# A change to a kernel

A Trainium2 kernel in raw Bass. Each change is traced through the code before it is run; then its result is given, and at the end why.

## The inputs

From the reference program:

~~~python
D_MODEL = 1024
BATCH = 1
SEQ = 512
DEPTH = 1
MIX_WIDTH = D_MODEL
N_BRANCH = 3
CONV_A_K = 3
CONF_K = 31
CHUNK = 128
SGU_HEADS = 8
SGU_HEAD_DIM = MIX_WIDTH // SGU_HEADS
D_FF = 4 * D_MODEL
EPS = 1e-6
IN_COLS = 3 * MIX_WIDTH + 2 * MIX_WIDTH + 2 * MIX_WIDTH + N_BRANCH * D_MODEL
SPLITS = tuple(int(s) for s in np.cumsum([MIX_WIDTH] * 7 + [D_MODEL] * 2))
kernel_name = "hybrid_conv_sgu_gated_block"
_drawn_inputs = setup_inputs
def setup_inputs(seed: int = 0) -> dict:
    key = jax.random.key(seed)
    ks = jax.random.split(key, 24)
    n = jax.random.normal
    f32 = jnp.float32
    def gain(k, shape):
        return 1.0 + 0.05 * n(k, shape, f32)
    return {
        "x": n(ks[0], (BATCH, SEQ, D_MODEL), f32),
        "norm_mix_pre": gain(ks[1], (DEPTH, D_MODEL)),
        "norm_mix_post": gain(ks[2], (DEPTH, D_MODEL)),
        "norm_ffn_pre": gain(ks[3], (DEPTH, D_MODEL)),
        "norm_ffn_post": gain(ks[4], (DEPTH, D_MODEL)),
        "w_in": n(ks[5], (DEPTH, D_MODEL, IN_COLS), f32) * D_MODEL ** -0.5,
        "conv_a_w": n(ks[6], (DEPTH, CONV_A_K, MIX_WIDTH), f32) * CONV_A_K ** -0.5,
        "conf_dw_w": n(ks[7], (DEPTH, CONF_K, MIX_WIDTH), f32) * CONF_K ** -0.5,
        "conf_dw_b": 0.02 * n(ks[8], (DEPTH, MIX_WIDTH), f32),
        "conf_ln_g": gain(ks[9], (DEPTH, MIX_WIDTH)),
        "conf_ln_b": 0.02 * n(ks[10], (DEPTH, MIX_WIDTH), f32),
        "sgu_ln_g": gain(ks[11], (DEPTH, MIX_WIDTH)),
        "sgu_ln_b": 0.02 * n(ks[12], (DEPTH, MIX_WIDTH), f32),
        "sgu_ws": n(ks[13], (DEPTH, SGU_HEADS, CHUNK, CHUNK), f32) * CHUNK ** -0.5,
        "sgu_b": 1.0 + 0.1 * n(ks[14], (DEPTH, SGU_HEADS, CHUNK), f32),
        "w_branch": n(ks[15], (DEPTH, N_BRANCH, MIX_WIDTH, D_MODEL), f32) * MIX_WIDTH ** -0.5,
        "w_out": n(ks[16], (DEPTH, D_MODEL, D_MODEL), f32) * D_MODEL ** -0.5,
        "w_ff1": n(ks[17], (DEPTH, D_MODEL, D_FF), f32) * D_MODEL ** -0.5,
        "w_ff2": n(ks[18], (DEPTH, D_FF, D_MODEL), f32) * D_FF ** -0.5,
    }
def setup_inputs(seed=0):
    import zlib
    import numpy as np
    out = dict(_drawn_inputs(seed))
    spreads = {}
    factors = {'conf_dw_b': 4.471,
     'conf_ln_g': 2.931,
     'conf_ln_b': 8.0,
     'sgu_ln_g': 4.687,
     'sgu_ln_b': 8.0}
    for name, (base, spread) in spreads.items():
        noise = np.random.default_rng([zlib.crc32(name.encode()), seed]).standard_normal(out[name].shape)
        drawn = base * np.exp(spread * noise) if base else spread * noise
        out[name] = __import__('jax').numpy.asarray(drawn.astype(out[name].dtype))
    for name, factor in factors.items():
        out[name] = (out[name] * factor).astype(out[name].dtype)
    return out
~~~

## The kernel

This version passes the check below. Parts that the changes do not touch are left out, as marked.

~~~python
from contextlib import ExitStack
import concourse.bass as bass
from concourse import mybir
F32 = mybir.dt.float32
F32R = mybir.dt.float32r
ALU = mybir.AluOpType
ACT = mybir.ActivationFunctionType
P = 128
D = 1024
SEQ = 512
KT = D // P
CH = SEQ // P
HALF = D // 2
CONV_A = 3
CONF_K = 31
PAD = CONF_K - 1
QUARTERS = 4
EPS = 1e-6
ROOT_D = 32
assert ROOT_D ** 2 == D
RING = 4
RAW = 2
WARM, WARM_AGAIN = 20, 6
V_BLOCKS = ((0, 0), (0, 1), (0, 2), (1, 0), (1, 1), (1, 2), (0, 3), (1, 3), (2, 0), (2, 1), (2, 2), (2, 3),
            (3, 0), (3, 1), (3, 2), (3, 3))
V_TURNS = {(0, 1): 1, (1, 2): 2, (2, 1): 3}
COL_A = 0
COL_CONF = COL_A + CONV_A
COL_CONF_B = COL_CONF + CONF_K
COL_LN_G = COL_CONF_B + 1
COL_LN_B = COL_LN_G + 1
COL_SGU_G = COL_LN_B + 1
COL_SGU_B = COL_SGU_G + 1
COLS = COL_SGU_B + 1
ROW_MIX_PRE, ROW_MIX_POST, ROW_FFN_PRE, ROW_FFN_POST = range(4)
U_V = 0
U_MIX = U_V + 2 * CH
PER_TILE = 6
U_GATE = U_MIX + PER_TILE * KT
U_OUT = U_GATE + 3 * 2 * KT
U_FF = U_OUT + KT
HALF_T = SEQ // 2
UP, DOWN = 0, 1
ORDER = ((1, 2, 5, 3, 6, 7, 4), (5, 1, 2, 3, 6, 7, 4))
PER_BLOCK = 2 * len(ORDER[UP])
PER_QUARTER = 2 * PER_BLOCK
UNITS = U_FF + QUARTERS * PER_QUARTER
BLOCK_UNITS = KT
SET_OF = {1: "11", 2: "12", 4: "22", 5: "22-21", 3: "21+12-11-22", 6: "21-22-11", 7: "11-21"}
X_DONE = {"11": 4, "12": 4, "22": 7, "22-21": 8, "21+12-11-22": 9, "21-22-11": 10, "11-21": 11}
H_ORDER = ("22", "22-21", "11", "12", "21+12-11-22", "21-22-11", "11-21")
H_SLOT = {"22": 4, "22-21": 0, "11-21": 0, "11": 1, "21-22-11": 1, "12": 2, "21+12-11-22": 3}
LOADED = {1: (0, 0), 2: (1, 0), 3: (1, 1), 5: (0, 0)}
ADDED = {5: (0, 1), 6: (1, 1), 4: (1, 0), 7: (0, 1)}
SLOTS = 10
def slot_of(f, product):
    return {1: 0, 2: 2, 3: 6, 7: 6}.get(product, 8 if f == DOWN else 4)
def ff_unit(q, f, product, h):
    return U_FF + q * PER_QUARTER + f * PER_BLOCK + 2 * ORDER[f].index(product) + h
def piece_of(u):
    q, n = divmod(u - U_FF, PER_QUARTER)
    f, n = divmod(n, PER_BLOCK)
    return q, f, ORDER[f][n // 2], n % 2
def stands_alone(u):
    return piece_of(u)[:3] == (QUARTERS - 1, DOWN, 7)
def is_loaded(u):
    return piece_of(u)[2] in LOADED or stands_alone(u)
def by_dma(u):
    return piece_of(u)[2] in (5, 6, 4) or stands_alone(u)
def ff_slot(u):
    _, f, product, h = piece_of(u)
    return (4 if stands_alone(u) else slot_of(f, product)) + h
def earlier_in_slot(u):
    return [v for v in range(U_FF, u) if ff_slot(v) == ff_slot(u)]
def ff_loads(u):
    many = sum(is_loaded(v) for v in earlier_in_slot(u))
    return 16 * (U_FF // RAW + 2 * many + 1 if ff_slot(u) < RAW else many + 1)
def side_loads(q, f):
    return 16 * (U_FF // RAW + 2 * (2 * q + f) + 2)
def sums_beside(q, f, h):
    return 2 * (2 * q + f) + h + 1
def sums_in_slot(u):
    return 16 * (sum(by_dma(v) for v in earlier_in_slot(u)) + 1)
def source(u, added=False):
    q, f, product, h = piece_of(u)
    k_half, n_half = (ADDED if added else LOADED)[3 if not added and stands_alone(u) else product]
    if f == DOWN:
        k_half = 1 - k_half
    at = 2 * (2 * k_half + n_half) if f == UP else CH * n_half + 2 * k_half
    return U_FF + (2 * q + f) * BLOCK_UNITS + at + h
def up_bank(q, product):
    return 4 if product == 2 else 2 * (q % 2) if product in (1, 6, 7, 4) else 2 - 2 * (q % 2)
def down_bank(q, product):
    return 6 if product == 2 else up_bank(q, product)
ON_TOP_OF = {6: 1, 7: 6, 4: 7, 3: 5}
ADDS = {1: (1, 0, 1), 2: (1, 0, 1), 5: (0, 1, -1), 3: (1, 1, -1), 6: (1, 1, -1), 7: (0, 1, -1), 4: (0, 0, 1)}
FIRST_SUMS = tuple((0, product) for product in (5, 1, 3, 4))
def is_read(q, product):
    return product != 2 or q == QUARTERS - 1
def sums_after(q, product, t):
    earlier = sum(2 * is_read(p, n) for p in range(q) for n in ORDER[DOWN])
    for n in ORDER[DOWN]:
        if n == product:
            return earlier + t + 1
        earlier += 2 * is_read(q, n)
SOURCE = {"22": "22", "11": "11", "12": "12", "22-21": "22", "11-21": "21", "21-22-11": "11",
          "21+12-11-22": "12"}
FINAL = (2, 3, 0, 1)
ADDED_ROWS = (2, 3)
SQUARES = ((2, 0), (3, 0), (2, 1), (3, 1), (0, 1), (1, 1), (0, 0), (1, 0))
LAST_PRODUCT = {(1, 0): 2, (1, 1): 6, (0, 1): 7, (0, 0): 4}
TAPS_OWN = (4, 4, 3, 4)
TAPS_NEXT = (3, 3)
N_OWN, N_NEXT = sum(TAPS_OWN), sum(TAPS_NEXT)
N_LATE = CONF_K - 1 - N_OWN - N_NEXT
BLOCKS = ((0, 0), (1, 0), (2, 0), (0, 1), (1, 1), (2, 1), (3, 0), (3, 1))
BLOCK_PIECES = ([(n, piece) for n in range(2) for piece in range(CH - 1)] +
                [(n, CH - 1) for n in range(2)] +
                [(n, piece) for n in range(2, len(BLOCKS)) for piece in range(CH)])
class Count:
    def __init__(self, first, i=None, per=0):
        self.first, self.i, self.per = first, i, per
    def plus(self, n):
        return Count(self.first + n, self.i, self.per)
    def times(self, n, more=0):
        here = n * self.first + more
        return here if self.i is None else self.i * (n * self.per) + here
    @property
    def ring(self):
        return self.first % RING
    @property
    def raw(self):
        return self.first % RAW
    def loads(self):
        here = 16 * (self.first // RAW + 1)
        return here if self.i is None else self.i * (16 * self.per // RAW) + here
def build(nc, x_d, units_d, cols_d, rows_d, ws_d, bs_d, out_d):
    kept_d = nc.dram_tensor("mixed_kept", (SEQ, D), F32, kind="Internal").ap()
    with ExitStack() as ctx:
        place = {}
        def sb(name, shape, dt=F32):
            place[name] = -(-nc.sbuf_base // 32) * 32
            return ctx.enter_context(nc.sbuf_tensor(name, shape, dt))
        def over(name, shape, first, skip=0, dt=F32):
            return nc.alloc_sbuf_tensor_at(name, shape, dt, offset=place[first] + 4 * skip)
        def sem(name):
            return ctx.enter_context(nc.semaphore(name))
        raw = sb("raw", [P, RAW, D])
        w_hi = sb("w_hi", [P, RING, D], F32R)
        w_lo = sb("w_lo", [P, RING, D], F32R)
        b_hi = sb("b_hi", [P, KT, SEQ], F32R)
        b_lo = sb("b_lo", [P, KT, SEQ], F32R)
        a_hi = sb("a_hi", [P, KT, SEQ], F32R)
        a_lo = sb("a_lo", [P, KT, SEQ], F32R)
        c_hi = sb("c_hi", [P, KT, SEQ], F32R)
        c_lo = sb("c_lo", [P, KT, SEQ], F32R)
        wide = sb("wide", [P, CH * D])
        by_token = wide[:, :].rearrange("p (c n) -> p c n", c=CH)
        merged = wide[:, :].rearrange("p (k t) -> p k t", k=KT)
        glu = sb("glu", [P, KT, PAD + SEQ])
        glu_flat = glu[:, :, :].rearrange("p k t -> p (k t)")
        row = [glu_flat[:, n * D:(n + 1) * D] for n in range(3)]
        weighted = glu_flat[:, 3 * D:4 * D]
        nrm = glu_flat[:, 0:KT * SEQ].rearrange("p (k t) -> p k t", k=KT)
        conf_flat = sb("conf", [P, KT * SEQ])
        conf = conf_flat[:, :].rearrange("p (k t) -> p k t", k=KT)
        resid = conf_flat[:, :].rearrange("p (c n) -> p c n", c=CH)
        v_tile = sb("v_tile", [P, CH, P])
        room = sb("room", [P, 6 * P])
        ws_raw = sb("ws_raw", [P, 2, P])
        bs_row = sb("bs_row", [P, 2, P])
        prod = sb("prod", [P, CONV_A - 1 + SEQ])
        duo = sb("duo", [P, 2, SEQ])
        th, h_copy = duo[:, 0, :], duo[:, 1, :]
        y_a = sb("y_a", [P, SEQ])
        u_act = sb("u_act", [P, SEQ])
        y_s = sb("y_s", [P, SEQ])
# ... lines 178 to 189 left out
        ps = ctx.enter_context(nc.psum_tensor("ps", [P, 8, 512], F32))
# ... lines 191 to 194 left out
        def set_over(name, first, skip=0, many=4):
            return over(name, [P, many, CH, HALF_T], first, skip * D, dt=F32R)
# ... lines 197 to 208 left out
        def plain(name, first, skip=0):
            return over(name, [P, CH, HALF_T], first, skip * D)
# ... lines 211 to 213 left out
        h_of = {"22": plain("h22", "duo"), "21": plain("h21", "y_a"), "11": plain("h11", "conf", 0),
                "12": plain("h12", "conf", 1)}
        back = over("back", [P, CH, D], "b_hi")
        end = over("end", [P, 4, D], "b_lo")
        end_row = end[:, 0, :]
# ... lines 219 to 264 left out
        merged_ready = sem("merged_ready")
        merged_hi = sem("merged_hi")
        merged_lo = sem("merged_lo")
        chan_sum = sem("chan_sum")
        stat_done = sem("stat_done")
        centred = sem("centred")
        squared = sem("squared")
        sq_sum = sem("sq_sum")
        var_step = sem("var_step")
        conf_rstd = sem("conf_rstd")
        scaled = sem("scaled")
        affine = sem("affine")
        silu_th = sem("silu_th")
        silu = sem("silu")
        y_c_hi = sem("y_c_hi")
        y_c_lo = sem("y_c_lo")
        block_done = sem("block_done")
        mixed_in = sem("mixed_in")
        x_copied = sem("x_copied")
        x_hi_ready = sem("x_hi_ready")
        x_lo_ready = sem("x_lo_ready")
        x_diff = sem("x_diff")
        mixed_kept = [sem(f"mixed_kept{n}") for n in range(CH)]
        back_loaded = sem("back_loaded")
        end_row_loaded = sem("end_row_loaded")
        kept = sem("kept")
        joined = sem("joined")
        rectified = sem("rectified")
        hidden = sem("hidden")
        hidden_diff = sem("hidden_diff")
        set_hi_ready = sem("set_hi_ready")
        set_lo_ready = sem("set_lo_ready")
        tile_done = sem("tile_done")
        mlp_sum = sem("mlp_sum")
        out_weighted = sem("out_weighted")
        end_root = sem("end_root")
        end_rstd = sem("end_rstd")
        out_ready = sem("out_ready")
        out_stored = sem("out_stored")
        out_added = sem("out_added")
        out_scaled = sem("out_scaled")
        def block_whole(engine, c, half, before, first_unit):
            if c < CH - 1:
                engine.wait_ge(block_done, before + BLOCKS.index((c, half)) + 1)
            else:
                engine.wait_ge(unit_done, first_unit + CH * (half + 1))
        block = ctx.enter_context(nc.Block())
        @block.sync
        def _(sp):
            def load(unit, slot):
                sp.dma_start(raw[:, slot, :], units_d[unit]).then_inc(raw_loaded[slot], 16)
            def x_load(c):
                sp.dma_start(resid[:, c, :], x_d[c * P:(c + 1) * P, :]).then_inc(x_loaded[c], 16)
            x_load(0)
            sp.dma_start(row[0], rows_d[ROW_MIX_PRE:ROW_MIX_PRE + 1, :].to_broadcast([P, D])
                         ).then_inc(rows_loaded, 16)
            for slot in range(RAW):
                load(slot, slot)
            x_load(1)
            for slot in range(RAW):
                sp.wait_ge(w_lo_ready, slot + 1)
                load(RAW + slot, slot)
                x_load(2 + slot)
            sp.dma_start(cols[:, :, :], cols_d).then_inc(cols_loaded, 16)
            with sp.Fori(2, U_FF // RAW) as i:
                for slot in range(RAW):
                    sp.wait_ge(w_lo_ready, i * RAW + (slot - RAW + 1))
                    load(i * RAW + slot, slot)
            def ff_load(q, f, product):
                for h in range(2):
                    u = ff_unit(q, f, product, h)
                    slot = ff_slot(u)
                    if earlier_in_slot(u) and slot < RAW:
                        sp.wait_ge(summed, sums_beside(q, f, h) - 2)
                    elif earlier_in_slot(u):
                        sp.wait_ge(w_lo_ready, earlier_in_slot(u)[-1] + 1)
                    elif slot < 2:
                        sp.wait_ge(w_lo_ready, u - RAW + 1)
                    elif slot < 4:
                        sp.wait_ge(spatial_done, KT)
                        sp.wait_ge(a_step, 3 * KT)
                        sp.wait_ge(s_step, 3 * KT)
                    elif slot < 6:
                        sp.wait_ge(y_c_lo, KT)
                    elif slot < 8:
                        sp.wait_ge(mixed_in, 4 * CH)
                    else:
                        sp.wait_ge(mixed_kept[CH - 2 + h], 16)
                        sp.wait_ge(sumsq_ready, 4 * CH)
                    sp.dma_start(slots[slot], units_d[source(u)]).then_inc(raw_loaded[slot], 16)
            def side_load(q, f):
                for h in range(2):
                    sp.wait_ge(w_lo_ready, ff_unit(q, f, 1, h) + 1)
                    sp.dma_start(slots[h], units_d[source(ff_unit(q, f, 7, h), added=True)]
                                 ).then_inc(raw_loaded[h], 16)
            ff_load(0, UP, 1)
            ff_load(0, UP, 2)
            ff_load(0, UP, 5)
            for c in range(CH):
                if c == CH - 1:
                    ff_load(0, UP, 3)
                sp.wait_ge(mixed_in, 4 * c + 4)
                kept = out_d if c in ADDED_ROWS else kept_d
                sp.dma_start(kept[c * P:(c + 1) * P, :], resid[:, c, :]).then_inc(mixed_kept[c], 16)
            side_load(0, UP)
            def behind_sums(q, f, product):
                u = ff_unit(q, f, product, 1)
                sp.wait_ge(raw_added[ff_slot(u)], sums_in_slot(u))
            for q in range(QUARTERS):
                if q == 1:
                    behind_sums(0, DOWN, 6)
                if q:
                    for product in (5, 1, 2, 3):
                        if (q, product) == (1, 2):
                            behind_sums(0, DOWN, 4)
                        ff_load(q, UP, product)
                    side_load(q, UP)
                for product in (5, 1, 2, 3):
                    if q == 0 and product == 5:
                        behind_sums(0, UP, 6)
                    elif q == 0 and product == 1:
                        behind_sums(0, DOWN, 5)
                    ff_load(q, DOWN, product)
                if q < QUARTERS - 1:
                    side_load(q, DOWN)
                else:
                    ff_load(q, DOWN, 7)
            sp.wait_ge(unit_done, ff_unit(QUARTERS - 1, UP, 4, 1) + 1)
            for c in range(CH):
                sp.wait_ge(mixed_kept[c], 16)
            sp.dma_start(end_row, rows_d[ROW_FFN_POST:ROW_FFN_POST + 1, :].to_broadcast([P, D])
                         ).then_inc(end_row_loaded, 16)
            sp.dma_start(back[:, 0:2, :], kept_d[0:2 * P, :].rearrange("(c p) n -> p c n", p=P)
                         ).then_inc(back_loaded, 16)
            for n, c in enumerate(FINAL):
                if c in ADDED_ROWS:
                    continue
                for half in range(2):
                    sp.wait_ge(out_ready, 2 * (n - len(ADDED_ROWS)) + half + 1)
                    w = slice(half * HALF, (half + 1) * HALF)
                    sp.dma_start(out_d[c * P:(c + 1) * P, w], by_token[:, c, w]).then_inc(out_stored, 16)
            sp.wait_ge(out_stored, 16 * 2 * (CH - len(ADDED_ROWS)))
            sp.wait_ge(out_added, 16 * len(ADDED_ROWS))
        @block.gpsimd
        def _(pool):
            nc.gpsimd.memset(power[:, :], -0.5).then_inc(consts_ready, 1)
            nc.gpsimd.memset(ident[:, :], 0.0).then_inc(consts_ready, 1)
            nc.gpsimd.memset(mean_of[:, :], 1.0 / D).then_inc(consts_ready, 1)
            nc.gpsimd.memset(ones[:, :].bitcast(F32), 1.0).then_inc(consts_ready, 1)
            pool.wait_ge(consts_ready, 4)
            nc.gpsimd.affine_select(out=ident[:, :], in_=ident[:, :], compare_op=ALU.not_equal,
                                    fill=1.0, base=0, pattern=[[-1, P]],
                                    channel_multiplier=1).then_inc(consts_ready, 1)
            steps = 0
            def inverse_rms(n, column, second=None):
                nonlocal steps
                pool.wait_ge(sumsq_ready, max(column, second or 0) + 1)
                other = 0.0 if second is None else sumsq[:, second:second + 1]
                nc.gpsimd.tensor_scalar(meansq[:, n:n + 1], sumsq[:, column:column + 1], other, EPS,
                                        ALU.add, ALU.add).then_inc(meansq_step, 1)
                steps += 1
                pool.wait_ge(meansq_step, steps)
                nc.gpsimd.tensor_tensor(rstd[:, n:n + 1], meansq[:, n:n + 1], power[:, 0:1],
                                        ALU.pow).then_inc(rstd_ready, 1)
            for c in range(CH):
                inverse_rms(c, c)
            def load_spatial(j, slot):
                pool.dma_start(ws_raw[:, slot, :], ws_d[j]).then_inc(spatial_loaded[slot], 16)
                pool.dma_start(bs_row[:, slot, :],
                               bs_d[j:j + 1, :].to_broadcast([P, P])).then_inc(spatial_loaded[slot], 16)
            def mask_spatial(slot, loads):
                pool.wait_ge(spatial_loaded[slot], loads)
                nc.gpsimd.affine_select(out=ws_raw[:, slot, :], in_=ws_raw[:, slot, :],
                                        compare_op=ALU.is_ge, fill=0.0, base=0, pattern=[[1, P]],
                                        channel_multiplier=-1).then_inc(ws_masked, 1)
            for j in range(2):
                load_spatial(j, j)
            pool.wait_ge(bn_ready, 3 * CH)
            nc.gpsimd.tensor_scalar(v_rstd[:, 0, :], mv[:, :, 1], 1.0, EPS, ALU.mult,
                                    ALU.add).then_inc(v_rstd_ready, 1)
            pool.wait_ge(v_rstd_ready, 1)
            nc.gpsimd.tensor_tensor(v_rstd[:, 1, :], v_rstd[:, 0, :], power[:, :],
                                    ALU.pow).then_inc(v_rstd_ready, 1)
            for j in range(KT):
                if j >= 2:
                    pool.wait_ge(s_step, 3 * (j - 1))
                    load_spatial(j, j % 2)
                mask_spatial(j % 2, 32 * (j // 2 + 1))
            for j in range(KT):
                pool.wait_ge(conf_tap, KT * (N_OWN + N_NEXT) + N_LATE * (j + 1))
                if j == 0:
                    pool.wait_ge(s_step, 3 * KT)
                    nc.gpsimd.tensor_copy(u_act[:, :], conf[:, j, :]).then_inc(chan_sum, 1)
                else:
                    pool.wait_ge(chan_sum, j)
                    nc.gpsimd.tensor_tensor(u_act[:, :], u_act[:, :], conf[:, j, :],
                                            ALU.add).then_inc(chan_sum, 1)
            for j in range(1, KT):
                pool.wait_ge(squared, j + 1)
                if j > 1:
                    pool.wait_ge(sq_sum, j - 1)
                nc.gpsimd.tensor_tensor(nrm[:, 0, :], nrm[:, 0, :], nrm[:, j, :],
                                        ALU.add).then_inc(sq_sum, 1)
            def add_block(q, f, product, halves=(0, 1)):
                for h in halves:
                    u = ff_unit(q, f, product, h)
                    slot = ff_slot(u)
                    if is_loaded(u):
                        pool.wait_ge(raw_loaded[slot], ff_loads(u))
                    else:
                        pool.wait_ge(w_lo_ready, earlier_in_slot(u)[-1] + 1)
                    pool.dma_start(slots[slot], units_d[source(u, added=True)],
                                   accum_op=ALU.add).then_inc(raw_added[slot], 16)
            for c in range(CH):
                if c == CH - 1:
                    add_block(0, UP, 5)
                inverse_rms(CH + 2 * c, CH + 3 * c, CH + 3 * c + 1)
                inverse_rms(CH + 2 * c + 1, CH + 3 * c + 2)
            for q in range(QUARTERS):
                add_block(q, UP, 6)
                if q:
                    add_block(q, UP, 4)
                else:
                    for h in range(2):
                        add_block(0, UP, 4, (h,))
                        add_block(0, DOWN, 5, (h,))
                if q == QUARTERS - 1:
                    add_block(q, DOWN, 7)
                add_block(q, DOWN, 6)
                if q < QUARTERS - 1:
                    add_block(q + 1, UP, 5)
                add_block(q, DOWN, 4)
                if q < QUARTERS - 1:
                    add_block(q + 1, DOWN, 5)
            for n, c in enumerate(FINAL):
                if n == len(ADDED_ROWS):
                    for m, added in enumerate(ADDED_ROWS):
                        pool.wait_ge(out_scaled, m + 1)
                        pool.wait_ge(mixed_kept[added], 16)
                        pool.dma_start(out_d[added * P:(added + 1) * P, :], by_token[:, added, :],
                                       accum_op=ALU.add).then_inc(out_added, 16)
                first = min(SQUARES.index((c, half)) for half in range(2))
                pool.wait_ge(sumsq_ready, 4 * CH + first + 1)
                nc.gpsimd.tensor_scalar(meansq[:, 3 * CH + n:3 * CH + n + 1],
                                        sumsq[:, 4 * CH + first:4 * CH + first + 1], EPS, 0.0,
                                        ALU.add, ALU.add).then_inc(meansq_step, 1)
        @block.scalar
        def _(act):
            def copy_hi(dst, src, scale=1.0):
                return nc.scalar.activation(dst, src, ACT.Copy, scale=scale)
            def split_hi(u, into=None, free=True):
                act.wait_ge(raw_loaded[u.raw], u.loads())
                if free and u.first >= RING:
                    act.wait_ge(unit_done, u.times(1, 1 - RING))
                copy_hi(w_hi[:, u.ring, :] if into is None else into,
                        raw[:, u.raw, :]).then_inc(w_hi_ready, 1)
            def ff_hi(u, into=None, free=True):
                slot = ff_slot(u)
                q, f, product, h = piece_of(u)
                if by_dma(u):
                    act.wait_ge(raw_added[slot], sums_in_slot(u))
                elif product == 7:
                    act.wait_ge(summed, sums_beside(q, f, h))
                else:
                    act.wait_ge(raw_loaded[slot], ff_loads(u))
                if free:
                    act.wait_ge(unit_done, u + 1 - RING)
                copy_hi(w_hi[:, u % RING, :] if into is None else into, slots[slot]).then_inc(w_hi_ready, 1)
            def after(u):
                act.wait_ge(unit_done, u.times(1, 1))
            def sum_squares(n, src, dump):
                nc.scalar.activation(dump, src, ACT.Square, scale=1 / ROOT_D,
                                     accum_out=sumsq[:, n:n + 1]).then_inc(sumsq_ready, 1)
            def turned_hi(n, c, dst, banks):
                for g in range(2):
                    act.wait_ge(turned, 2 * n + g + 1)
                    copy_hi(dst[:, 4 * g:4 * g + 4, c * P:(c + 1) * P],
                            ps[:, banks + g, :].rearrange("p (k t) -> p k t", k=4)
                            ).then_inc(act_hi_ready, 1)
            for c in range(CH):
                act.wait_ge(x_loaded[c], 16)
                sum_squares(c, resid[:, c, :].rearrange("p (b n) -> p b n", b=2),
                            ps[:, 2 * c:2 * c + 2, :])
                if c == 0:
                    split_hi(Count(0))
                elif c < CH - 1:
                    split_hi(Count(c + 1))
                    turned_hi(c, c, a_hi, 2 * c)
                if c == 0:
                    turned_hi(0, 0, a_hi, 0)
                    split_hi(Count(1))
            turned_hi(CH - 1, CH - 1, a_hi, 2 * (CH - 1))
            for n in range(2 * CH):
                u = Count(U_V + n)
                after(u)
                if n % CH == CH - 1:
                    half = n // CH
                    for c in range(CH):
                        nc.scalar.activation(by_token[:, c, half * HALF:(half + 1) * HALF],
                                             ps[:, half * CH + c, :],
                                             ACT.Gelu_apprx_tanh).then_inc(v_ready, 1)
                split_hi(u.plus(RING))
            def mix_tile(u, j, b):
                tile = j.times(1)
# ... lines 569 to 615 left out
            def gate(u, n, b):
                after(u)
                if n.first >= 2:
                    act.wait_ge(gated, n.times(1, -1))
                nc.scalar.activation(duo[:, b, :], ps[:, 2 * b, :], ACT.Tanh,
                                     scale=0.5).then_inc(gate_ready, 1)
                split_hi(u.plus(RING))
            def behind_branch(u):
                after(u.plus(1))
                split_hi(u.plus(1 + RING))
# ... lines 626 to 670 left out
            def first_ff(units):
                for n in units:
                    act.wait_ge(unit_done, U_OUT + n + 1)
                    ff_hi(U_FF + n, free=False)
            def part(c):
                return slice(c % 2 * P, (c % 2 + 1) * P)
            def x_turned(c):
# ... lines 678 to 690 left out
                if c >= 2:
                    if c == 2:
                        act.wait_ge(block_done, len(BLOCKS) - 2)
                    if c == 3:
                        act.wait_ge(unit_done, U_FF)
                    act.wait_ge(x_diff, c - 1)
                    copy_hi(xs_hi["22-21"][:, :, part(c)], x_of["22-21"][:, :, part(c)]).then_inc(x_hi_ready, 1)
            def x_difference_hi(name, done):
                act.wait_ge(x_diff, done)
                copy_hi(xs_hi[name], x_of[name][:, :, :]).then_inc(x_hi_ready, 1)
# ... lines 701 to 716 left out
            def done(q, f, product, h):
                act.wait_ge(unit_done, ff_unit(q, f, product, h) + 1)
            def split_behind(q, f, product, h):
                u = ff_unit(q, f, product, h) + RING
                if u < UNITS:
                    ff_hi(u)
            def keep(q, product, name, h=None):
                bank = up_bank(q, product)
                if h is None:
                    dst, src = h_of[name][:, :, :], ps[:, bank:bank + 2, :]
                    src = src.rearrange("p b (e t) -> p (b e) t", e=2)
                else:
                    dst = h_of[name][:, 2 * h:2 * h + 2, :]
                    src = ps[:, bank + h, :].rearrange("p (e t) -> p e t", e=2)
                nc.scalar.activation(dst, src, ACT.Copy).then_inc(kept, 1)
            def rectify(q, n, name, sign):
                h = h_of[name][:, :, :]
                nc.scalar.activation(h, h, ACT.Relu, scale=sign).then_inc(rectified, 1)
                act.wait_ge(rectified, 4 * q + n)
                nc.scalar.activation(h, h, ACT.Square).then_inc(hidden, 1)
            def set_hi(q, name):
                copy_hi(hs_hi[name], h_of[SOURCE[name]][:, :, :]).then_inc(set_hi_ready, 1)
            for q in range(QUARTERS):
                done(q, UP, 1, 0)
                if q:
                    act.wait_ge(set_lo_ready, len(H_ORDER) * q)
                keep(q, 1, "22", 0)
                split_behind(q, UP, 1, 0)
# ... lines 745 to 804 left out
                set_hi(q, "12")
                for product in ORDER[DOWN]:
                    for h in range(2):
                        if ff_unit(q, DOWN, product, h) + RING < UNITS:
                            done(q, DOWN, product, 1)
                            split_behind(q, DOWN, product, h)
                    if product == 5:
                        act.wait_ge(hidden_diff, 4 * q + 4)
# ... lines 813 to 816 left out
                    if q == QUARTERS - 1 and product == 7:
                        act.wait_ge(out_weighted, 4)
                        act.wait_ge(sumsq_ready, 4 * CH + 4)
                        for n, c in enumerate(ADDED_ROWS):
                            act.wait_ge(end_rstd, n + 1)
                            nc.scalar.activation(by_token[:, c, :], last_weighted[c], ACT.Copy,
# ... lines 823 to 838 left out
        def _(dve):
            def lo(dst, src, hi, scale=None):
                if scale is None:
                    return nc.vector.tensor_tensor(dst, src, hi, ALU.subtract)
                return nc.vector.scalar_tensor_tensor(out=dst, in0=src, scalar=scale, in1=hi,
                                                      op0=ALU.mult, op1=ALU.subtract)
            def split_lo(u, into=None, hi=None):
                dve.wait_ge(w_hi_ready, u.times(1, 1))
                lo(w_lo[:, u.ring, :] if into is None else into, raw[:, u.raw, :],
                   w_hi[:, u.ring, :] if hi is None else hi).then_inc(w_lo_ready, 1)
            def ff_lo(u, into=None, hi=None):
                dve.wait_ge(w_hi_ready, u + 1)
                lo(w_lo[:, u % RING, :] if into is None else into, slots[ff_slot(u)],
                   w_hi[:, u % RING, :] if hi is None else hi).then_inc(w_lo_ready, 1)
            def after(u):
                dve.wait_ge(unit_done, u.times(1, 1))
            def turned_lo(n, c, hi, dst, banks):
                for g in range(2):
                    dve.wait_ge(act_hi_ready, 2 * n + g + 1)
                    lo(dst[:, 4 * g:4 * g + 4, c * P:(c + 1) * P],
                       ps[:, banks + g, :].rearrange("p (k t) -> p k t", k=4),
                       hi[:, 4 * g:4 * g + 4, c * P:(c + 1) * P]).then_inc(act_lo_ready, 1)
# ... lines 861 to 875 left out
            def statistics(half):
                for c in range(CH):
                    dve.wait_ge(v_ready, half * CH + c + 1)
                    nc.vector.bn_stats(bn[:, c, half, :],
                                       by_token[:, c, half * HALF:(half + 1) * HALF]).then_inc(bn_ready, 1)
# ... lines 881 to 897 left out
            def conf_taps(tile, first, many, before):
                for n in range(many):
                    k = first + n
                    if not (isinstance(before(n), int) and before(n) == 0):
                        dve.wait_ge(conf_tap, before(n))
                    nc.vector.scalar_tensor_tensor(
                        out=conf[:, tile, :], in0=glu[:, tile, k:k + SEQ],
                        scalar=cols[:, tile, COL_CONF + k:COL_CONF + k + 1], in1=conf[:, tile, :],
                        op0=ALU.mult, op1=ALU.add).then_inc(conf_tap, 1)
# ... lines 907 to 910 left out
                def taps_own(step):
                    nonlocal own
                    done = own
                    own += TAPS_OWN[step]
                    conf_taps(tile, 1 + done, TAPS_OWN[step],
                              lambda n: j.times(N_OWN + N_NEXT, done + n))
                def taps_next(step):
                    nonlocal late
                    if first:
                        return
                    done = late
                    late += TAPS_NEXT[step]
                    conf_taps(j.times(1, -1), 1 + N_OWN + done, TAPS_NEXT[step],
                              lambda n: j.times(N_OWN + N_NEXT, done + n - N_NEXT))
# ... lines 925 to 1055 left out
            def part(c):
                return slice(c % 2 * P, (c % 2 + 1) * P)
            def x_lo(name, done, at=slice(0, HALF_T)):
                dve.wait_ge(x_hi_ready, done)
                lo(xs_lo[name][:, :, at], x_of[name][:, :, at], xs_hi[name][:, :, at]).then_inc(x_lo_ready, 1)
# ... lines 1061 to 1104 left out
            def minus(dst, first, second):
                return nc.vector.scalar_tensor_tensor(out=dst[:, :, :], in0=first[:, :, :], scalar=-1.0,
                                                      in1=second[:, :, :], op0=ALU.mult, op1=ALU.subtract)
            def done(q, f, product, h):
                dve.wait_ge(unit_done, ff_unit(q, f, product, h) + 1)
            def split_behind(q, f, product, h):
                u = ff_unit(q, f, product, h) + RING
                if u < UNITS:
                    ff_lo(u)
            def sum_beside(q, f, h):
                slot = slots[slot_of(f, 7) + h]
                dve.wait_ge(raw_loaded[h], side_loads(q, f))
                dve.wait_ge(w_lo_ready, ff_unit(q, f, 3, h) + 1)
                nc.vector.tensor_tensor(slot, slot, slots[h], ALU.add).then_inc(summed, 1)
            def join(q, product, name, h=None):
                bank = up_bank(q, product)
                if h is None:
                    at, src = h_of[name][:, :, :], ps[:, bank:bank + 2, :].rearrange("p b (e t) -> p (b e) t", e=2)
                else:
                    at = h_of[name][:, 2 * h:2 * h + 2, :]
                    src = ps[:, bank + h, :].rearrange("p (e t) -> p e t", e=2)
                nc.vector.tensor_tensor(at, src, at, ALU.add).then_inc(joined, 1)
            def set_lo(q, name):
                dve.wait_ge(set_hi_ready, len(H_ORDER) * q + H_ORDER.index(name) + 1)
                lo(hs_lo[name], h_of[SOURCE[name]][:, :, :], hs_hi[name]).then_inc(set_lo_ready, 1)
            def difference(q, n, first, second):
                nc.vector.tensor_tensor(h_of[first if n == 1 else second][:, :, :], h_of[first][:, :, :],
                                        h_of[second][:, :, :], ALU.subtract).then_inc(hidden_diff, 1)
            def half_of(n_half):
                return slice(n_half * HALF, (n_half + 1) * HALF)
            def add_product(q, product, t):
                m_half, n_half, sign = ADDS[product]
                if sums_after(q, product, t) > 2:
                    dve.wait_ge(mlp_sum, sums_after(q, product, t) - 2)
                y = by_token[:, 2 * m_half + t, half_of(n_half)]
                src = ps[:, down_bank(q, product) + t, :]
                if (q, product) in FIRST_SUMS:
                    nc.vector.tensor_scalar(y, src, float(sign), None, ALU.mult).then_inc(mlp_sum, 1)
                else:
                    nc.vector.tensor_tensor(y, y, src, ALU.add if sign > 0 else ALU.subtract
                                            ).then_inc(mlp_sum, 1)
            def weigh(c, half):
                nc.vector.tensor_tensor(last_weighted[c][:, half_of(half)], by_token[:, c, half_of(half)],
                                        end_row[:, half_of(half)], ALU.mult).then_inc(out_weighted, 1)
            def finish(n, halves=(0, 1)):
                c = FINAL[n]
                scale = rstd[:, 3 * CH + n:3 * CH + n + 1]
                if 0 in halves:
                    dve.wait_ge(end_root, n + 1)
                    nc.vector.reciprocal(scale, scale).then_inc(end_rstd, 1)
                    if c in ADDED_ROWS:
                        return
                    dve.wait_ge(end_rstd, n + 1)
                for half in halves:
                    nc.vector.scalar_tensor_tensor(out=by_token[:, c, half_of(half)],
                                                   in0=last_weighted[c][:, half_of(half)],
                                                   scalar=scale,
                                                   in1=back[:, c, half_of(half)], op0=ALU.mult,
                                                   op1=ALU.add).then_inc(out_ready, 1)
            for q in range(QUARTERS):
# ... lines 1165 to 1222 left out
                    split_behind(q, UP, 6, 0)
                split_behind(q, UP, 6, 1)
                done(q, UP, 7, 0)
                dve.wait_ge(kept, 5 * q + 4)
                join(q, 7, "11", 0)
                dve.wait_ge(hidden, 4 * q + 2)
                dve.wait_ge(set_lo_ready, len(H_ORDER) * q + 1)
                difference(q, 1, "22", "21")
                split_behind(q, UP, 7, 0)
                done(q, UP, 7, 1)
                join(q, 7, "11", 1)
                split_behind(q, UP, 7, 1)
                set_lo(q, "22-21")
                set_lo(q, "11")
                done(q, UP, 4, 0)
                split_behind(q, UP, 4, 0)
                dve.wait_ge(hidden, 4 * q + 3)
                dve.wait_ge(hidden_diff, 4 * q + 1)
                difference(q, 2, "11", "21")
                done(q, UP, 4, 1)
                split_behind(q, UP, 4, 1)
                dve.wait_ge(hidden_diff, 4 * q + 2)
                dve.wait_ge(set_lo_ready, len(H_ORDER) * q + 3)
                minus(h_of["11"], h_of["22"], h_of["11"]).then_inc(hidden_diff, 1)
                set_lo(q, "12")
                dve.wait_ge(hidden_diff, 4 * q + 3)
                dve.wait_ge(set_lo_ready, len(H_ORDER) * q + 4)
                minus(h_of["12"], h_of["11"], h_of["12"]).then_inc(hidden_diff, 1)
                if q == 0:
                    dve.wait_ge(turned, 4 * CH)
                for n, product in enumerate(ORDER[DOWN]):
                    dve.wait_ge(tile_done, len(ORDER[DOWN]) * q + n + 1)
                    if is_read(q, product) and product != 5:
                        add_product(q, product, 0)
                    if product == 3 and q < QUARTERS - 1:
                        sum_beside(q, DOWN, 1)
                    last_set = {1: "21+12-11-22", 2: "21-22-11", 3: "11-21"}.get(product)
                    if last_set:
                        set_lo(q, last_set)
                    if product == 2 and q < QUARTERS - 1:
                        sum_beside(q, DOWN, 0)
                    if q == QUARTERS - 1 and product == 6:
                        for c in (2, 3):
                            weigh(c, 0)
                    if q == QUARTERS - 1 and product == 7:
                        dve.wait_ge(out_weighted, 4)
                        finish(0)
                        finish(1)
                    if q == QUARTERS - 1 and product == 4:
                        dve.wait_ge(mlp_sum, sums_after(q, product, 0))
                        weigh(0, 0)
                        dve.wait_ge(out_weighted, 7)
                        finish(2, (0,))
                    done(q, DOWN, product, 1)
                    if is_read(q, product) and product != 5:
                        add_product(q, product, 1)
                    for h in range(2):
                        if q == QUARTERS - 1 and product == 6:
                            dve.wait_ge(mlp_sum, sums_after(q, product, 1))
                            weigh(2 + h, 1)
                        split_behind(q, DOWN, product, h)
                    if product == 5:
                        for t in range(2):
                            add_product(q, product, t)
                    if q < QUARTERS - 1:
                        continue
                    if product == 2:
                        dve.wait_ge(end_row_loaded, 16)
                        dve.wait_ge(back_loaded, 16)
                    elif product == 7:
                        dve.wait_ge(mlp_sum, sums_after(q, product, 1))
                        for c in (0, 1):
                            weigh(c, 1)
                    elif product == 4:
                        dve.wait_ge(mlp_sum, sums_after(q, product, 1))
                        weigh(1, 0)
            finish(2, (1,))
            dve.wait_ge(out_weighted, 8)
            finish(3)
        @block.tensor
        def _(pe):
            def products(bank, left_hi, left_lo, right_hi, right_lo, first, final, on_top=False):
                nc.tensor.matmul(ps[:, bank, :], left_hi, right_hi, start=first, stop=False,
                                 skip_group_check=on_top)
                nc.tensor.matmul(ps[:, bank, :], left_hi, right_lo, start=False, stop=False,
                                 skip_group_check=on_top)
                return nc.tensor.matmul(ps[:, bank, :], left_lo, right_hi, start=False, stop=final,
                                        skip_group_check=on_top)
            def ready(u):
                pe.wait_ge(w_lo_ready, u.times(1, 1))
            def channel_unit(u, hi, low, bank, before_tile=None):
                ready(u)
                for k in range(KT):
                    if before_tile:
                        before_tile(k)
                    w = slice(k * P, (k + 1) * P)
                    mm = products(bank, w_hi[:, u.ring, w], w_lo[:, u.ring, w], hi[:, k, :], low[:, k, :],
                                  k == 0, k == KT - 1)
                mm.then_inc(unit_done, 1)
            def token_block(c, piece, hi, low, right_hi, right_lo, bank):
                for n in range(2):
                    k = 2 * piece + n
                    t, w = slice(c * P, (c + 1) * P), slice(n * HALF, (n + 1) * HALF)
                    mm = products(bank, hi[:, k, t], low[:, k, t], right_hi[:, w], right_lo[:, w],
                                  k == 0, k == KT - 1)
                return mm
            def token_unit(u, piece, half, hi, low):
                ready(u)
                for c in range(CH):
                    mm = token_block(c, piece, hi, low, w_hi[:, u.ring, :], w_lo[:, u.ring, :],
                                     half * CH + c)
                mm.then_inc(unit_done, 1)
            def turn(n, c, banks):
                pe.wait_ge(normed, n + 1)
                for g in range(2):
                    for k in range(4):
                        at = (4 * g + k) * P
                        mm = nc.tensor.transpose(ps[:, banks + g, k * P:(k + 1) * P],
                                                 by_token[:, c, at:at + P], ident[:, :])
                    mm.then_inc(turned, 1)
            def resident_products(first_unit, hi, low, second_hi, second_lo, before_piece, between):
                for n, piece in BLOCK_PIECES:
                    c, half = BLOCKS[n]
                    u = Count(first_unit + half * CH + piece)
                    if c == 0:
                        ready(u)
                        if half == 0:
                            before_piece(piece)
                    w = ((w_hi[:, u.ring, :], w_lo[:, u.ring, :]) if half == 0 else
                         (resident(second_hi, piece), resident(second_lo, piece)))
                    mm = token_block(c, piece, hi, low, *w, 2 * c + half)
                    if c == CH - 1:
                        mm.then_inc(unit_done, 1)
                    elif piece == CH - 1:
                        mm.then_inc(block_done, 1)
                    between(n, piece)
            def s_v_block(c, n):
                u = Count(U_V + n)
                return token_block(c, n, a_hi, a_lo, w_hi[:, u.ring, :], w_lo[:, u.ring, :], c)
            def keep_warm(many):
                for _ in range(many):
                    nc.tensor.matmul(ps[:, 7, :], ones[:, :], ones[:, :].unsqueeze(1).to_broadcast([P, CH, P]),
                                     start=True, stop=True)
# ... lines 1366 to 1392 left out
            def pair(u, hi, low, b, whole=None):
                channel_unit(u, a_hi, a_lo, 2 * b)
                if whole is not None:
                    pe.wait_ge(whole, KT)
                channel_unit(u.plus(1), hi, low, 2 * b + 1)
# ... lines 1398 to 1417 left out
            def turn_between(n, piece):
                for c in range(CH - 1):
                    if (n, piece) == (BLOCKS.index((c, 1)) + 2, 1):
                        turn(CH + c, c, 2 * c)
            resident_products(U_OUT, c_hi, c_lo, a_hi, a_lo,
                              lambda piece: pe.wait_ge(merged_lo, 2 * piece + 2), turn_between)
            def on(product):
                return product in ON_TOP_OF
# ... lines 1426 to 1443 left out
            def down_tile(q, product, t):
                hi, low = hs_hi[SET_OF[product]], hs_lo[SET_OF[product]]
                again = on(product) or (product == 2 and q > 0)
                at = slice(t * P, (t + 1) * P)
                for k in range(CH):
                    u = ff_unit(q, DOWN, product, k // 2)
                    w = slice(k % 2 * HALF, (k % 2 + 1) * HALF)
                    mm = products(down_bank(q, product) + t, hi[:, k, at], low[:, k, at],
                                  w_hi[:, u % RING, w], w_lo[:, u % RING, w], k == 0 and not again,
                                  k == CH - 1, again)
                return mm
            def up_bank_free(q, product, h):
                if product in (1, 5) and q and h == 0:
                    pe.wait_ge(mlp_sum, sums_after(q - 1, {1: 3, 5: 4}[product], 1))
                elif product == 2 and q == 0 and h == 0:
                    pe.wait_ge(x_lo_ready, 6)
                elif product == 2 and h == 0:
                    pe.wait_ge(joined, 5 * q - 4)
                elif product in (3, 6):
                    pe.wait_ge(kept, 5 * q + {3: 3, 6: 1}[product] + h)
                elif product in (7, 4):
                    pe.wait_ge(joined, 5 * q + {7: 2, 4: 4}[product] + h)
            def down_bank_free(q, product, t):
                if product == 5 and t == 0:
                    pe.wait_ge(kept, 5 * q + 5)
                elif product == 1 and t == 0:
                    pe.wait_ge(rectified, 4 * q + 4)
                elif on(product):
                    pe.wait_ge(mlp_sum, sums_after(q, ON_TOP_OF[product], t))
            for q in range(QUARTERS):
                for product in ORDER[UP]:
                    for h in range(2):
# ... lines 1476 to 1478 left out
                        up_unit(q, product, h, (lambda: turn(2 * CH - 1, CH - 1, 2 * (CH - 1)))
                                if (q, product, h) == (0, 2, 0) else None)
                for product in ORDER[DOWN]:
                    for h in range(2):
                        ready(Count(ff_unit(q, DOWN, product, h)))
                    pe.wait_ge(set_lo_ready, len(H_ORDER) * q + H_ORDER.index(SET_OF[product]) + 1)
                    down_bank_free(q, product, 0)
                    down_tile(q, product, 0).then_inc(tile_done, 1)
                    down_bank_free(q, product, 1)
                    down_tile(q, product, 1).then_inc(unit_done, 2)
SILU_TILES = {5: (0,), 6: (1, 2, 3), 7: (4, 5, 6, 7)}
def resident(buffer, n):
    return buffer[:, 2 * n:2 * n + 2, :].rearrange("p k t -> p (k t)")
def kernel(x, norm_mix_pre, norm_mix_post, norm_ffn_pre, norm_ffn_post, w_in, conv_a_w, conf_dw_w,
# ... lines 1493 to 1497 left out
    def channel_units(w):
        return w.reshape(KT, P, -1, P).transpose(2, 1, 0, 3).reshape(-1, P, D)
    def token_units(w):
        return w.reshape(CH, 2, P, 2, HALF).transpose(3, 0, 2, 1, 4).reshape(-1, P, D)
# ... lines 1502 to 1504 left out
    def interleave(*parts):
        return np.stack([channel_units(p) for p in parts], axis=1).reshape(-1, P, D)
# ... lines 1507 to 1524 left out
    ins = [nc.dram_tensor(name, a.shape, F32, kind="ExternalInput").ap() for name, a in arrays.items()]
    out = nc.dram_tensor("y_out", (SEQ, D), F32, kind="ExternalOutput").ap()
# ... lines 1527 to 1530 left out
~~~

## The check

Each version is built for the chip and then run in the instruction-level simulator with its race detector on. The run must end, and the outputs must be finite and agree with the reference within bounds. A version can fail by a data race, a semaphore race, a deadlock, NaN or inf, wrong values, a read of memory that it has not written, or a refusal by the build. The simulator fills memory that was never written with NaN and refuses most reads of bytes that still belong to an earlier tile. The race detector takes semaphore waits and drains, with what follows from them, as order. Queue order serves between TensorE's matmuls and transposes, except in the row-tile case below; on another engine it does not order a compute instruction's write after an earlier compute instruction's read, whatever the distance. It also counts as data races, when nothing orders them, two engines on one PSUM bank and 32-partition quadrant, reads included; two matmuls from different row tiles of one tiling mode into one bank and quadrant; and two Pool instructions in which different Q7 cores both read or both write the same 16 partitions, the cores being counted from each operand's start partition. A wait on an engine's compute instruction covers its earlier compute instructions. Most reads of SBUF or PSUM bytes last written under another tensor's name are refused, padding included.

## Change 1, to the kernel above

~~~diff
--- before.py
+++ after.py
@@ -106,7 +106,7 @@
 SOURCE = {"22": "22", "11": "11", "12": "12", "22-21": "22", "11-21": "21", "21-22-11": "11",
           "21+12-11-22": "12"}
 FINAL = (2, 3, 0, 1)
-ADDED_ROWS = (2, 3)
+ADDED_ROWS = (2,)
 SQUARES = ((2, 0), (3, 0), (2, 1), (3, 1), (0, 1), (1, 1), (0, 0), (1, 0))
 LAST_PRODUCT = {(1, 0): 2, (1, 1): 6, (0, 1): 7, (0, 0): 4}
 TAPS_OWN = (4, 4, 3, 4)
@@ -330,8 +330,8 @@
                 for slot in range(RAW):
                     sp.wait_ge(w_lo_ready, i * RAW + (slot - RAW + 1))
                     load(i * RAW + slot, slot)
-            def ff_load(q, f, product):
-                for h in range(2):
+            def ff_load(q, f, product, halves=(0, 1)):
+                for h in halves:
                     u = ff_unit(q, f, product, h)
                     slot = ff_slot(u)
                     if earlier_in_slot(u) and slot < RAW:
@@ -375,9 +375,12 @@
                     behind_sums(0, DOWN, 6)
                 if q:
                     for product in (5, 1, 2, 3):
-                        if (q, product) == (1, 2):
-                            behind_sums(0, DOWN, 4)
-                        ff_load(q, UP, product)
+                        if product == 1:
+                            ff_load(q, UP, 1, (0,))
+                            behind_sums(q - 1, DOWN, 4)
+                            ff_load(q, UP, 1, (1,))
+                        else:
+                            ff_load(q, UP, product)
                     side_load(q, UP)
                 for product in (5, 1, 2, 3):
                     if q == 0 and product == 5:
@@ -497,7 +500,7 @@
                 if q < QUARTERS - 1:
                     add_block(q + 1, DOWN, 5)
             for n, c in enumerate(FINAL):
-                if n == len(ADDED_ROWS):
+                if n == 2:
                     for m, added in enumerate(ADDED_ROWS):
                         pool.wait_ge(out_scaled, m + 1)
                         pool.wait_ge(mixed_kept[added], 16)
~~~

### Trace

1. The hunks, in order.
 - H1: `ADDED_ROWS` goes from (2, 3) to (2,). It steers the target of the kept rows (`out_d` or `kept_d`), the final stores, ScalarE's scaling loop, `finish`, Pool's accumulating stores, and the counts of `out_ready`, `out_stored`, `out_added`.
 - H2: `ff_load` gains `halves=(0, 1)`.
 - H3: for q = 1, 2, 3 the loads of (q, UP, 1) become half 0, `behind_sums(q - 1, DOWN, 4)`, half 1. The old wait stood before product 2, for q = 1 only.
 - H4: Pool's accumulate point becomes `n == 2` instead of `n == len(ADDED_ROWS)`.

2. H2 and H3: can the new SP wait close a cycle? Take q = 1. `behind_sums(0, DOWN, 4)` waits on `raw_added[9]`, since `slot_of(DOWN, 4)` is 8 and h is 1. The increment comes from Pool's `add_block(0, DOWN, 4)`. Pool's order before it is (0, DOWN, 6), then (1, UP, 5), then (0, DOWN, 4). The (1, UP, 5) add waits for `raw_loaded` of slots 4 and 5, and SP issues `ff_load(1, UP, 5)` first in the tuple (5, 1, 2, 3), before the new wait.

3. The (0, DOWN, 4) add is not loaded, so it waits `w_lo_ready` past its slot's previous user, (0, DOWN, 6, h). DOWN order is (5, 1, 2, 3, 6, 7, 4), so product 6 is split four units ahead, behind product 2. That split needs the sums of (0, DOWN, 6) and the splits before it, whose loads SP has already issued. It needs nothing of (1, UP, 1). The same shape holds at q = 2 and q = 3: the awaited add depends on quarter q - 1 units and on (q, UP, 5), both issued earlier.

4. Does half 0's own wait fit? `ff_load(1, UP, 1, (0,))` waits `summed >= sums_beside(1, UP, 0) - 2` = 5 - 2 = 3, and half 1 waits 4. Those are `sum_beside(0, DOWN, 0)` and `(0, DOWN, 1)`, done by VectorE at products 2 and 3. They read the DOWN side loads, which SP issued at the end of quarter 0. The order of loads within each slot is unchanged, so `ff_loads` still counts right. H2 and H3 close.

5. H1 on SP's keeping loop: for c = 3, `kept` is now `kept_d`, so row 3 of the residual goes to `kept_d[384:512]`, with `mixed_kept[3]` still raised by 16. The slot 9 load waits `mixed_kept[CH - 2 + 1]` = `mixed_kept[3]`, so the semaphore still covers the read of `resid`.

6. H1 on the final stores. `FINAL` is (2, 3, 0, 1). c = 2 is skipped. For n = 1 the waits are `2 * (1 - 1) + half + 1` = 1, 2; for n = 2 they are 3, 4; for n = 3 they are 5, 6. VectorE's `out_ready` increments are two from `finish(1)`, one from `finish(2, (0,))`, one from `finish(2, (1,))` and two from `finish(3)`: six in that order. The last `out_stored` wait is 16 * 2 * 3 = 96, met by six stores. `out_added` waits 16, met by Pool's single accumulate. Counts agree.

7. H4: at n = 2 Pool runs the loop over (2,) and waits `out_scaled >= 1`. Without H4 it would run at n = 1, so H4 keeps the old position. ScalarE's loop now covers only c = 2, with `end_rstd >= 1`. The `out_scaled` increment lies on left-out lines but sits in that same loop over `ADDED_ROWS`. No deadlock is visible.

8. `finish(1)` on VectorE: c = 3. Before the change it returned after the reciprocal, through `if c in ADDED_ROWS: return`. Now it goes on: `dve.wait_ge(end_rstd, 2)`, then for both halves `scalar_tensor_tensor` with `in0=last_weighted[3]`, `in1=back[:, 3, half_of(half)]`, output `by_token[:, 3, ...]`. The wait `end_rstd` orders the scalar, and `out_weighted >= 4` orders `last_weighted[3]`. The operands are legal for VectorE in SBUF.

9. Who writes `back[:, 3, :]`? `back = over("back", [P, CH, D], "b_hi")` lays a second tensor over `b_hi`'s 16 KiB, row 3 being the bytes from 12 KiB to 16 KiB. The only printed write under that name is SP's `back[:, 0:2, :]` from `kept_d[0:2 * P, :]`, which fills rows 0 and 1. The diff leaves this load alone. SP's program is printed whole, and Pool's printed DMAs do not touch `back`. Row 3 of the residual sits in `kept_d` and never returns to SBUF.

10. Could the bytes be legal anyway? They were last written as `b_hi` or as a set laid over it, hence under another tensor's name, and the check refuses such a read. The definition of `last_weighted` is on left-out lines. Were its row 3 to lie in `back[:, 3, :]`, the read would be allowed and the result would be the weighted row plus its scaled copy, a wrong value instead. Nothing printed suggests that placement.

11. Does any ordering fault come first? The write of `by_token[:, 3]` follows `weigh(3, …)` through `out_weighted`. ScalarE's squares come before the `end_root` that `finish` waits for, the exact lines being left out. The store of `out_d` row 3 now has no earlier write to conflict with.

12. Weighing: the load reordering and the semaphore counts close. The read of `back[:, 3, :]` in `finish(1)` happens on every schedule, with no load into those bytes under that name. The forecast is a refused read of memory holding another tensor's data, with wrong values as the lesser possibility through the unseen placement of `last_weighted`.

Verdict before the run: it reads memory that it has not written, or goes out of bounds (chance of passing: 4 in 100).

### Result

The version read memory that it had not written, or went out of bounds.

~~~text
RuntimeError: Attempt to read data for sbuf tensor back_70 (id: 60) accessed memory that's potentially conflicting with
  - x_plain_hi_51 (line 145, 
~~~

## Trying a fix

Step 9 found this fault. The message's back_70 (id 60) is `back`, read by `finish(1)`; x_plain_hi_51, a tensor over the same bytes, was placed by line 145, the `return` in `over`. The message is cut after that line number. Row 3 needs its load.

~~~diff
--- before.py
+++ after.py
@@ -400,4 +400,5 @@
             sp.dma_start(back[:, 0:2, :], kept_d[0:2 * P, :].rearrange("(c p) n -> p c n", p=P)
                          ).then_inc(back_loaded, 16)
+            sp.dma_start(back[:, 3, :], kept_d[3 * P:4 * P, :]).then_inc(back_loaded, 16)
             for n, c in enumerate(FINAL):
                 if c in ADDED_ROWS:
@@ -1292,5 +1293,5 @@
                     if product == 2:
                         dve.wait_ge(end_row_loaded, 16)
-                        dve.wait_ge(back_loaded, 16)
+                        dve.wait_ge(back_loaded, 32)
                     elif product == 7:
                         dve.wait_ge(mlp_sum, sums_after(q, product, 1))
~~~

The new load follows `mixed_kept[3]` and the last UP unit, so its source is written and the x sets are likely free. VectorE waits for 32, both loads in full, before `finish(1)`. No wait rests on 16 any more. The remaining risk is a left-out line: a placement of `last_weighted` over row 3, or an ordering fault in the final stage that the refused read hid. Chance of passing: 84 in 100.

The patched version passed the check.

The pass confirms that the second load and the wait for 32 end the refused read, and that no second fault showed behind it; the patched version was not run on a chip. The patch cures the fault and gives up no part of the change. The two points that the forecast left open, the placement of `last_weighted` and the final ordering, rest on left-out lines; the run found no fault there. No other printed place needs mending.

## Why change 1 failed

The deciding rule is the check's: most reads of SBUF or PSUM bytes last written under another tensor's name are refused, and VectorE's read of `back` in `finish(1)` is one of them. Before the change, `if c in ADDED_ROWS:` with `return` kept `finish(1)` from reading row 3 of `back`; `ADDED_ROWS = (2,)` took that guard away.

The wait has to be for 32 because two loads now raise `back_loaded`: the DMA page of the Trainium skill says that only the full increment means all data landed.

A chip would be harmed (not run): by the code, row 3 would get leftover bytes instead of its residual, whatever the checker says.

The trace in hindsight. Steps 8 and 9 decided it, and both hold. Recounted: the slot of (0, DOWN, 4, 1) is 9; the `summed` waits are 3 and 4; the `out_ready` waits run from 1 to 6; the `out_stored` total is 96. Steps 7, 10 and 11 touched left-out lines and said so. The first result settles step 10's doubt: the read was refused, so the bytes did not hold a `last_weighted` row written as `back`. The load reordering of steps 2 to 4 gets support from the patched version, which keeps it and passes, though no run tested it alone.

To carry over. When a change to a row list sends a row down another path, list every buffer row that the new path reads and check that a load or another write fills it under that name, and that a wait before the read covers that write in full.
